# Rope tables, key rotation and first-group query rotation moved from the main trace into lane tasks

A Trainium2 kernel in Tile, reviewed for correctness before it was run.

## The reference

~~~python
import math
import jax, jax.numpy as jnp
from jax import lax
import numpy as np
D_MODEL = 2048
BATCH = 1
SEQ = 512
DEPTH = 2
ROPE_THETA = 10000.0
ROPE_DIM = 64
Q_BLOCK = 128
NORM_EPS = 1e-6
NEG_INF = -1e30
DA_HEADS = 4
DA_QK_DIM = 64
DA_V_DIM = 128
DA_WIDTH = DA_HEADS * DA_V_DIM
DA_SUBLN_EPS = 1e-5
SW_HEADS = 16
SW_KV_HEADS = 2
SW_HEAD_DIM = 64
SW_WINDOW = 128
SW_WIDTH = SW_HEADS * SW_HEAD_DIM
SW_KV_WIDTH = SW_KV_HEADS * SW_HEAD_DIM
MLA_HEADS = 4
MLA_NOPE_DIM = 128
MLA_ROPE_DIM = 64
MLA_V_DIM = 128
MLA_Q_RANK = 512
MLA_KV_RANK = 512
MLA_WIDTH = MLA_HEADS * MLA_V_DIM
D_MIX = DA_WIDTH + SW_WIDTH + MLA_WIDTH
IN_SPLITS = (
    2 * DA_HEADS * DA_QK_DIM, 2 * DA_HEADS * DA_QK_DIM, DA_WIDTH, DA_WIDTH,
    SW_WIDTH, SW_KV_WIDTH, SW_KV_WIDTH, SW_WIDTH,
    MLA_Q_RANK, MLA_KV_RANK, MLA_ROPE_DIM, MLA_WIDTH,
)
D_IN = 5952
kernel_name = "hybrid_diffattn_swa_sink_mla_parallel_heads"
def rms_norm(x, w, eps=NORM_EPS):
    xf = x.astype(jnp.float32)
    xf = xf * lax.rsqrt(jnp.mean(xf * xf, axis=-1, keepdims=True) + eps)
    return xf.astype(x.dtype) * w
def rope_tables(positions, dim):
    inv_freq = jnp.power(ROPE_THETA, -jnp.arange(0, dim, 2, dtype=jnp.float32) / dim)
    ang = positions.astype(jnp.float32)[..., None] * inv_freq
    return jnp.cos(ang), jnp.sin(ang)
def apply_rope(x, cos, sin):
    half = x.shape[-1] // 2
    x1, x2 = x[..., :half], x[..., half:]
    c, s = cos.astype(x.dtype), sin.astype(x.dtype)
    return jnp.concatenate([x1 * c - x2 * s, x2 * c + x1 * s], axis=-1)
def to_query_blocks(q):
    B, S = q.shape[:2]
    nb = S // Q_BLOCK
    qb = q.reshape((B, nb, Q_BLOCK) + q.shape[2:])
    return jnp.moveaxis(qb, 1, 0), nb
def from_query_blocks(o):
    o = jnp.moveaxis(o, 0, 1)
    return o.reshape((o.shape[0], o.shape[1] * o.shape[2]) + o.shape[3:])
def diff_attention(q, k, v, lam, subln_w, lam_init):
    S = q.shape[1]
    scale = q.shape[-1] ** -0.5
    qb, nb = to_query_blocks(q)
    k_pos = jnp.arange(S)
    def block(args):
        qblk, i = args
        s = jnp.einsum('bqhcd,bkhcd->bhcqk', qblk, k).astype(jnp.float32) * scale
        q_pos = i * Q_BLOCK + jnp.arange(Q_BLOCK)
        s = jnp.where(k_pos[None, :] <= q_pos[:, None], s, NEG_INF)
        p = jax.nn.softmax(s, axis=-1)
        a = (p[:, :, 0] - lam * p[:, :, 1]).astype(v.dtype)
        return jnp.einsum('bhqk,bkhd->bqhd', a, v)
    o = from_query_blocks(lax.map(block, (qb, jnp.arange(nb))))
    o = rms_norm(o, subln_w, DA_SUBLN_EPS) * (1.0 - lam_init)
    return o.reshape(o.shape[0], o.shape[1], -1)
def causal_attention(q, k, v, scale):
    S = q.shape[1]
    qb, nb = to_query_blocks(q)
    k_pos = jnp.arange(S)
    def block(args):
        qblk, i = args
        s = jnp.einsum('bqhd,bkhd->bhqk', qblk, k).astype(jnp.float32) * scale
        q_pos = i * Q_BLOCK + jnp.arange(Q_BLOCK)
        s = jnp.where(k_pos[None, :] <= q_pos[:, None], s, NEG_INF)
        p = jax.nn.softmax(s, axis=-1).astype(v.dtype)
        return jnp.einsum('bhqk,bkhd->bqhd', p, v)
    o = from_query_blocks(lax.map(block, (qb, jnp.arange(nb))))
    return o.reshape(o.shape[0], o.shape[1], -1)
def sliding_window_attention(q, k, v, sinks):
    B, S, Hq, d = q.shape
    Hkv = k.shape[2]
    rep = Hq // Hkv
    W = SW_WINDOW
    nb = S // W
    qb = q.reshape(B, nb, W, Hkv, rep, d)
    def band(t):
        tb = t.reshape(B, nb, W, Hkv, d)
        prev = jnp.concatenate([jnp.zeros_like(tb[:, :1]), tb[:, :-1]], axis=1)
        return jnp.concatenate([prev, tb], axis=2)
    kb, vb = band(k), band(v)
    s = jnp.einsum('bnqgrd,bnkgd->bngrqk', qb, kb).astype(jnp.float32) * (d ** -0.5)
    qi = jnp.arange(W)[:, None]
    kj = jnp.arange(2 * W)[None, :]
    rel = qi + W - kj
    in_band = (rel >= 0) & (rel < W)
    has_prev = (jnp.arange(nb) > 0)[:, None, None] | (kj >= W)[None]
    mask = in_band[None] & has_prev
    s = jnp.where(mask[None, :, None, None], s, NEG_INF)
    sink = jnp.broadcast_to(sinks.astype(jnp.float32).reshape(1, 1, Hkv, rep, 1, 1),
                            s.shape[:-1] + (1,))
    p = jax.nn.softmax(jnp.concatenate([s, sink], axis=-1), axis=-1)[..., :-1].astype(v.dtype)
    o = jnp.einsum('bngrqk,bnkgd->bnqgrd', p, vb)
    return o.reshape(B, S, Hq * d)
def hybrid_layer(x, cos, sin, layer, pre_w, post_w, w_in, lq1, lk1, lq2, lk2, subln_w,
                 sinks, q_norm_w, kv_norm_w, w_uq, w_ukv, w_out):
    B, S, _ = x.shape
    h = rms_norm(x, pre_w)
    proj = h @ w_in
    offsets = np.cumsum(IN_SPLITS)[:-1].tolist()
    a_q, a_k, a_v, a_g, b_q, b_k, b_v, b_g, c_q, c_kv, c_kr, c_g = jnp.split(proj, offsets, axis=-1)
    cos4, sin4 = cos[:, :, None, :], sin[:, :, None, :]
    cos5, sin5 = cos4[:, :, :, None], sin4[:, :, :, None]
    qa = apply_rope(a_q.reshape(B, S, DA_HEADS, 2, DA_QK_DIM), cos5, sin5)
    ka = apply_rope(a_k.reshape(B, S, DA_HEADS, 2, DA_QK_DIM), cos5, sin5)
    va = a_v.reshape(B, S, DA_HEADS, DA_V_DIM)
    lam_init = 0.8 - 0.6 * math.exp(-0.3 * layer)
    lam = (jnp.exp(jnp.sum(lq1.astype(jnp.float32) * lk1.astype(jnp.float32)))
           - jnp.exp(jnp.sum(lq2.astype(jnp.float32) * lk2.astype(jnp.float32))) + lam_init)
    y_a = diff_attention(qa, ka, va, lam, subln_w, lam_init)
    qb = apply_rope(b_q.reshape(B, S, SW_HEADS, SW_HEAD_DIM), cos4, sin4)
    kb = apply_rope(b_k.reshape(B, S, SW_KV_HEADS, SW_HEAD_DIM), cos4, sin4)
    vb = b_v.reshape(B, S, SW_KV_HEADS, SW_HEAD_DIM)
    y_b = sliding_window_attention(qb, kb, vb, sinks)
    qc = (rms_norm(c_q, q_norm_w) @ w_uq).reshape(B, S, MLA_HEADS, MLA_NOPE_DIM + MLA_ROPE_DIM)
    q_nope, q_rope = qc[..., :MLA_NOPE_DIM], apply_rope(qc[..., MLA_NOPE_DIM:], cos4, sin4)
    kvc = (rms_norm(c_kv, kv_norm_w) @ w_ukv).reshape(B, S, MLA_HEADS, MLA_NOPE_DIM + MLA_V_DIM)
    k_nope, vc = kvc[..., :MLA_NOPE_DIM], kvc[..., MLA_NOPE_DIM:]
    k_rope = apply_rope(c_kr[:, :, None, :], cos4, sin4)
    qc = jnp.concatenate([q_nope, q_rope], axis=-1)
    kc = jnp.concatenate([k_nope, jnp.broadcast_to(k_rope, (B, S, MLA_HEADS, MLA_ROPE_DIM))], axis=-1)
    y_c = causal_attention(qc, kc, vc, (MLA_NOPE_DIM + MLA_ROPE_DIM) ** -0.5)
    y = jnp.concatenate([y_a, y_b, y_c], axis=-1) * jax.nn.silu(jnp.concatenate([a_g, b_g, c_g], axis=-1))
    out = y @ w_out
    return x + rms_norm(out, post_w)
def setup_inputs(seed: int = 0) -> dict:
    key = jax.random.key(seed)
    ks = jax.random.split(key, 16)
    f32 = jnp.float32
    L = DEPTH
    def nrm(k, shape, scale):
        return jax.random.normal(k, shape, f32) * scale
    return {
        "x": nrm(ks[0], (BATCH, SEQ, D_MODEL), 1.0),
        "positions": jnp.broadcast_to(jnp.arange(SEQ, dtype=jnp.int32), (BATCH, SEQ)),
        "pre_norm_w": 1.0 + nrm(ks[1], (L, D_MODEL), 0.02),
        "post_norm_w": 1.0 + nrm(ks[2], (L, D_MODEL), 0.02),
        "w_in": nrm(ks[3], (L, D_MODEL, D_IN), D_MODEL ** -0.5),
        "diff_lambda_q1": nrm(ks[4], (L, DA_QK_DIM), 0.1),
        "diff_lambda_k1": nrm(ks[5], (L, DA_QK_DIM), 0.1),
        "diff_lambda_q2": nrm(ks[6], (L, DA_QK_DIM), 0.1),
        "diff_lambda_k2": nrm(ks[7], (L, DA_QK_DIM), 0.1),
        "diff_subln_w": 1.0 + nrm(ks[8], (L, DA_V_DIM), 0.02),
        "sink_logits": nrm(ks[9], (L, SW_HEADS), 0.5),
        "mla_q_norm_w": 1.0 + nrm(ks[10], (L, MLA_Q_RANK), 0.02),
        "mla_kv_norm_w": 1.0 + nrm(ks[11], (L, MLA_KV_RANK), 0.02),
        "w_uq": nrm(ks[12], (L, MLA_Q_RANK, MLA_HEADS * (MLA_NOPE_DIM + MLA_ROPE_DIM)), MLA_Q_RANK ** -0.5),
        "w_ukv": nrm(ks[13], (L, MLA_KV_RANK, MLA_HEADS * (MLA_NOPE_DIM + MLA_V_DIM)), MLA_KV_RANK ** -0.5),
        "w_out": nrm(ks[14], (L, D_MIX, D_MODEL), D_MIX ** -0.5),
    }
def reference(x, positions, pre_norm_w, post_norm_w, w_in, diff_lambda_q1, diff_lambda_k1,
              diff_lambda_q2, diff_lambda_k2, diff_subln_w, sink_logits, mla_q_norm_w,
              mla_kv_norm_w, w_uq, w_ukv, w_out):
    cos, sin = rope_tables(positions, ROPE_DIM)
    for layer in range(DEPTH):
        x = hybrid_layer(x, cos, sin, layer, pre_norm_w[layer], post_norm_w[layer], w_in[layer],
                         diff_lambda_q1[layer], diff_lambda_k1[layer], diff_lambda_q2[layer],
                         diff_lambda_k2[layer], diff_subln_w[layer], sink_logits[layer],
                         mla_q_norm_w[layer], mla_kv_norm_w[layer], w_uq[layer], w_ukv[layer],
                         w_out[layer])
    return x
_drawn_inputs = setup_inputs
def setup_inputs(seed=0):
    import zlib
    import numpy as np
    out = dict(_drawn_inputs(seed))
    spreads = {}
    factors = {'diff_subln_w': 2.792, 'sink_logits': 4.444, 'mla_q_norm_w': 8.0, 'mla_kv_norm_w': 8.0}
    for name, (base, spread) in spreads.items():
        noise = np.random.default_rng([zlib.crc32(name.encode()), seed]).standard_normal(out[name].shape)
        drawn = base * np.exp(spread * noise) if base else spread * noise
        out[name] = __import__('jax').numpy.asarray(drawn.astype(out[name].dtype))
    for name, factor in factors.items():
        out[name] = (out[name] * factor).astype(out[name].dtype)
    return out
~~~

## The kernel before

This version passed the check below.

Parts that the change does not touch are left out, as marked.

~~~python
import math
from collections import deque
from contextlib import ExitStack, nullcontext
import numpy as np
import concourse.bass as bass
import concourse.tile as tile
from concourse import mybir
from concourse.masks import make_identity
from concourse._compat import with_exitstack
F32 = mybir.dt.float32
F32R = mybir.dt.float32r
I32 = mybir.dt.int32
AF = mybir.ActivationFunctionType
ALU = mybir.AluOpType
AX = mybir.AxisListType
P = 128
S = 512
NB = S // P
DM = 2048
KT = DM // P
DEPTH = 2
NEG = -1e30
EPS = 1e-6
SUB_EPS = 1e-5
MAGIC = 12582912.0
RSQRT_SEED = 0x5F3759DF
A_Q, A_K, A_V, A_G = 0, 512, 1024, 1536
B_Q, B_K, B_G = 2048, 3072, 3328
C_Q, C_KV, C_KR, C_G = 4352, 4864, 5376, 5440
_NAMES = ["x", "positions", "pre_norm_w", "post_norm_w", "w_in", "diff_lambda_q1",
# ... lines 31 to 42 left out
class Lanes:
# ... lines 44 to 47 left out
    def add(self, fn, *args):
        task = {"make": lambda lane: fn(lane, *args), "ready": 0.0, "until": None, "done": False}
        self.queue.append(task)
        return task
    def step(self, i, draw=True):
        if self.lane[i] is None:
            if not self.queue or not draw:
# ... lines 55 to 73 left out
    def tick(self):
        for i in range(2):
            self.step(i)
    def finish_until(self, cond, draw=lambda: True):
        while not cond():
            if not (self.step(0, draw()) | self.step(1, draw())):
                ready = [t["ready"] for t in self.lane if t is not None and t["ready"] > self.now]
                assert ready, "a lane waits for something that is issued later"
                self.now = min(ready)
    def finish(self, *tasks):
        self.finish_until(lambda: all(t["done"] for t in tasks),
                          lambda: any(t is q for t in tasks for q in self.queue))
@with_exitstack
def trunk(ctx: ExitStack, tc: tile.TileContext, ins, inv_freq, out):
    nc = tc.nc
    PS = bass.MemoryType.PSUM
    const = ctx.enter_context(tc.tile_pool(name="const", bufs=1))
    w2 = ctx.enter_context(tc.tile_pool(name="w2", bufs=1))
    wraw = ctx.enter_context(tc.tile_pool(name="wraw", bufs=N_RAW))
    wsp = ctx.enter_context(tc.tile_pool(name="wsp", bufs=N_SPLIT))
    small = ctx.enter_context(tc.tile_pool(name="small", bufs=8))
    layer_c = ctx.enter_context(tc.tile_pool(name="layer_c", bufs=1))
    psg = ctx.enter_context(tc.tile_pool(name="psg", bufs=4, space=PS))
    psa = ctx.enter_context(tc.tile_pool(name="psa", bufs=2, space=PS))
    dram = ctx.enter_context(tc.tile_pool(name="dram", bufs=1, space=bass.MemoryType.DRAM))
    def slot(name, tag, dt=F32, shape=(P, S)):
        return w2.tile(list(shape), dt, name=name, tag=tag, bufs=SLOTS[tag])
    def bank(name, lane):
        return psa.tile([P, S], F32, name=name, tag=f"b{lane}")
    def sm(name, n=4, dt=F32):
        return small.tile([P, n], dt, name=name, tag=f"sm{n}")
    lanes = Lanes()
    V = nc.vector
    A = nc.scalar
    def late(ins, pin=True):
        if pin:
            tc.keep_in_program_order(ins)
# ... lines 111 to 113 left out
    def transpose(out_, in_):
        lanes.now += 0.107
        nc.tensor.transpose(out_, in_, ident)
    def split(hi, lo, src, scale=None, behind=False, E=V):
        if scale is None:
            late(A.copy(hi, src), behind)
# ... lines 120 to 123 left out
    def rsqrt(x, name, n=4):
        y, u = sm(name, n), sm("rsq_u", n)
        V.tensor_scalar(u.bitcast(I32), x.bitcast(I32), 1, None, op0=ALU.arith_shift_right)
        V.tensor_scalar(y.bitcast(I32), u.bitcast(I32), -1, RSQRT_SEED, op0=ALU.mult, op1=ALU.add)
        for _ in range(3):
            V.tensor_tensor(u, y, y, op=ALU.mult)
# ... lines 130 to 132 left out
    ident = const.tile([P, P], F32, name="ident")
    make_identity(nc, ident)
    act_hi = const.tile([P, 2, KT, 256], F32R, name="act_hi")
    act_lo = const.tile([P, 2, KT, 256], F32R, name="act_lo")
    ones_r = const.tile([P, P], F32R, name="ones_r")
    ones_f = const.tile([P, 2], F32, name="ones_f")
    nc.gpsimd.memset(ones_f, 1.0)
    A.activation(ones_r, ident, AF.Copy, scale=0.0, bias=1.0)
    causal = const.tile([P, S], F32, name="causal")
    nc.gpsimd.memset(causal, 0.0)
    nc.gpsimd.affine_select(out=causal[:, 384:512], in_=causal[:, 384:512], pattern=[[-1, P]],
                            compare_op=ALU.is_ge, fill=NEG, base=0, channel_multiplier=1)
    band = const.tile([P, 256], F32, name="band")
    nc.gpsimd.memset(band, 0.0)
    nc.gpsimd.affine_select(out=band[:, 0:128], in_=band[:, 0:128], pattern=[[1, P]],
                            compare_op=ALU.is_gt, fill=NEG, base=0, channel_multiplier=-1)
    nc.gpsimd.affine_select(out=band[:, 128:256], in_=band[:, 128:256], pattern=[[-1, P]],
                            compare_op=ALU.is_ge, fill=NEG, base=0, channel_multiplier=1)
    x_mid = dram.tile([S, DM], F32, name="x_mid")
    y_spill = [dram.tile([P, 8, S], F32, name=f"y_spill{l}") for l in range(DEPTH)]
    tabs = [const.tile([P, NB, 64], F32, name=n) for n in ("cos", "sin")]
    def rope_tables():
        pos_i = sm("pos_i", NB, I32)
        freq = slot("freq", "et", shape=(P, 32))
        nc.gpsimd.dma_start(out=pos_i, in_=ins["positions"].rearrange("b (m p) -> p (b m)", p=P))
        nc.gpsimd.dma_start(out=freq, in_=inv_freq.partition_broadcast(P))
        co, si = tabs
        pos = sm("pos", NB)
        V.tensor_copy(pos, pos_i)
        H = 32 * NB
        room = [slot("angles", "rot") for _ in range(2)]
        ang, r, t, *ks = (room[i // 4][:, H * (i % 4):H * (i % 4) + H] for i in range(6))
        for m in range(NB):
            V.tensor_scalar(ang[:, 32 * m:32 * m + 32], freq, pos[:, m:m + 1], None, op0=ALU.mult)
        pc = two_pi_pieces()
        V.tensor_copy(r, ang)
        for k, e in zip(ks, (22, 11, 0)):
            V.tensor_scalar(t, r, 1.0 / (2 * math.pi * 2.0 ** e), MAGIC, op0=ALU.mult, op1=ALU.add)
            V.tensor_scalar(k, t, -MAGIC, None, op0=ALU.add)
            if e:
# ... lines 173 to 179 left out
        V.tensor_scalar(t, t, -MAGIC, None, op0=ALU.add)
        for j in range(3):
            V.scalar_tensor_tensor(r, t, -pc[j], r, op0=ALU.mult, op1=ALU.add)
        lim = 3.1415925
        V.tensor_scalar(r, r, lim, -lim, op0=ALU.min, op1=ALU.max)
        V.tensor_scalar(t, r, -1.0, None, op0=ALU.mult)
        V.tensor_tensor(t, t, r, op=ALU.max)
        V.tensor_scalar(t, t, -1.0, math.pi / 2, op0=ALU.mult, op1=ALU.add)
        rv, tv = (z.rearrange("p (m f) -> p m f", f=32) for z in (r, t))
        A.activation(co[:, :, 0:32], tv, AF.Sin)
        A.activation(si[:, :, 32:64], rv, AF.Sin)
        V.tensor_copy(co[:, :, 32:64], co[:, :, 0:32])
        V.tensor_scalar(si[:, :, 0:32], si[:, :, 32:64], -1.0, None, op0=ALU.mult)
    def rope(dst, src, m, heads, tables, dup=0):
        co, si = tables
        n, z = heads * 64, dup * 64
        t = slot("rope", "et")
        u = t[:, n:2 * n] if dup else dst
        t = t[:, 0:n]
        sv, tv, uv = (x.rearrange("p (h d) -> p h d", d=64) for x in (src, t, u))
        V.tensor_tensor(tv[:, :, 0:32], sv[:, :, 32:64],
                        si[:, m:m + 1, 0:32].broadcast_to([P, heads, 32]), op=ALU.mult)
        V.tensor_tensor(tv[:, :, 32:64], sv[:, :, 0:32],
                        si[:, m:m + 1, 32:64].broadcast_to([P, heads, 32]), op=ALU.mult)
        V.tensor_tensor(uv, sv, co[:, m:m + 1, :].broadcast_to([P, heads, 64]), op=ALU.mult)
        if dup:
            dv = dst[:, 0:2 * z].rearrange("p (h u d) -> p h u d", u=2, d=64)
            V.tensor_tensor(dv[:, :, 0, :], uv[:, 0:dup, :], tv[:, 0:dup, :], op=ALU.add)
            A.copy(dv[:, :, 1, :], dv[:, :, 0, :])
        if dup < heads:
            V.tensor_tensor(dst[:, 2 * z:], u[:, z:], t[:, z:], op=ALU.add)
    def rope_parts(src):
        co, si = tabs
        t = slot("rope", "et").rearrange("p (m c) -> p m c", m=NB)
        sv, tv = (z.rearrange("p m (h d) -> p m h d", d=64) for z in (src, t))
        def wide(table):
            d = table.shape[2]
            return table.rearrange("p m (o d) -> p m o d", o=1).broadcast_to([P, NB, 2, d])
        V.tensor_tensor(tv[:, :, :, 0:32], sv[:, :, :, 32:64], wide(si[:, :, 0:32]), op=ALU.mult)
        V.tensor_tensor(tv[:, :, :, 32:64], sv[:, :, :, 0:32], wide(si[:, :, 32:64]), op=ALU.mult)
        V.tensor_tensor(sv, sv, wide(co), op=ALU.mult)
        return t
    def scaled_tables(r, half, to):
        mm_ = slice(2 * half, 2 * half + 2)
        rb = r[:, mm_].rearrange("p (m o) -> p m o", o=1).broadcast_to([P, 2, 64])
        for src, dst in zip(tabs, to):
            V.tensor_tensor(dst[:, mm_, :], src[:, mm_, :], rb, op=ALU.mult)
    ahead, behind, fine = [False], [True], [False]
    def stream(w, segs, nk, C, rows=0, before=None):
        for k0 in range(0, nk, 2):
            raw = wraw.tile([P, 2, S], F32, name="raw", tag="raw")
            c = 0
            for off, width in segs:
                nc.sync.dma_start(
                    out=raw[:, :, c:c + width],
                    in_=w[rows + k0 * P:rows + (k0 + 2) * P, off:off + width].rearrange("(k p) c -> p k c", p=P))
                c += width
            for i in range(2):
                if before:
                    before(rows // P + k0 + i)
                hi = wsp.tile([P, S], F32R, name="whi", tag="whi")[:, 0:C]
                lo = wsp.tile([P, S], F32R, name="wlo", tag="wlo")[:, 0:C]
                with (tc.high_priority() if ahead[0] else nullcontext()):
                    split(hi, lo, raw[:, i, 0:C], behind=behind[0], E=nc.gpsimd if ahead[0] or i else V)
                behind[0] = False
                yield k0 + i, hi, lo
    def three(out_ap, a, b, first, last):
        (ah, al), (bh, bl) = a, b
        mm(out_ap, ah, bh, start=first, stop=False)
        mm(out_ap, ah, bl, start=False, stop=False)
        mm(out_ap, al, bh, start=False, stop=last)
    def sweep(tiles, nk, jobs, after=None):
        def run(group):
            for job in jobs:
                for n, t in group:
                    job(t, n == 0, n == nk - 1)
                if fine[0] and job is not jobs[-1]:
                    lanes.tick()
            for n, t in group:
# ... lines 259 to 268 left out
    def act(k):
        return act_hi[:, :, k, :], act_lo[:, :, k, :]
    def act_block(k, m):
        c = slice((m % 2) * P, (m % 2) * P + P)
        return act_hi[:, m // 2, k, c], act_lo[:, m // 2, k, c]
    def cut(pair, j, n=P):
        return pair[0][:, j * n:(j + 1) * n], pair[1][:, j * n:(j + 1) * n]
    def gbanks(n):
        return [psg.tile([P, S], F32, name="g", tag="g") for _ in range(n)]
    def gemm_tok(block, w, segs, C, nk=KT, ms=range(NB), kruns=None, before=None):
        ps = gbanks(len(ms))
        def tiles():
# ... lines 281 to 292 left out
    def silu(ps, rows, gate):
# ... lines 294 to 296 left out
        V.scalar_tensor_tensor(gate, t, 1.0, gate, op0=ALU.add, op1=ALU.mult)
    def stack_q(lane, tag, tok_tiles, c0):
        t = bank("qT", lane)
        for m in range(NB):
# ... lines 301 to 306 left out
        return e, o
    def dup_k(lane, tok_tiles, c0, tag="k"):
        t = bank("kT", lane)
        for m in range(NB):
# ... lines 311 to 317 left out
    def causal_AV(lane, probs, v):
        def turn(js):
# ... lines 320 to 327 left out
            return hi, lo
        def use(js, pair):
            base = 0
            for j in js:
# ... lines 332 to 343 left out
        return o
    def softmax_rows(p, scores, n, mask, scale, den=None):
        mx, nm, rec = (sm(z, 1) for z in ("mx", "nm", "rec"))
        given = den is not None
# ... lines 348 to 372 left out
    def column(name, l, n):
        t = layer_c.tile([P, n], F32, name=f"{name}{l}")
# ... lines 375 to 379 left out
    def layer_constants(l):
        c = dict(qnw=column("mla_q_norm_w", l, 4), kvnw=column("mla_kv_norm_w", l, 4))
        lam_init = 0.8 - 0.6 * math.exp(-0.3 * l)
        sub = layer_c.tile([P, 1], F32, name=f"sub{l}")
        late(nc.sync.dma_start(out=sub, in_=ins["diff_subln_w"][l].rearrange("(p o) -> p o", o=1)))
        V.tensor_scalar(sub, sub, 0.5 * (1.0 - lam_init), None, op0=ALU.mult)
        sink = layer_c.tile([P, 16], F32, name=f"sink{l}")
        nsink = layer_c.tile([P, 16], F32, name=f"nsink{l}")
# ... lines 388 to 397 left out
        nlam = layer_c.tile([P, 1], F32, name=f"nlam{l}")
# ... lines 399 to 409 left out
    def feed(half, xs, pre, r_in, there, first=False):
        done = [0, 0]
        def turn(lane, u):
            c = slice(u * P, u * P + P)
            for n in range(4):
# ... lines 415 to 421 left out
                V.tensor_tensor(h, t.rearrange("p (k x) -> p k x", x=P),
                                pre[:, 4 * n:4 * n + 4].rearrange("p (k o) -> p k o", o=1).broadcast_to([P, 4, P]),
                                op=ALU.mult)
                split(act_hi[:, half, 4 * n:4 * n + 4, c], act_lo[:, half, 4 * n:4 * n + 4, c], h,
                      E=nc.gpsimd if first and u else V)
                done[u] += 1
            yield L_FEED2
        def scale(lane):
            yield L_SCALE
            ssps = [sm("ssp") for _ in range(2)]
            for n in range(4):
                for u in range(2):
                    sq = slot("sq", f"qE{lane}")
                    late(A.activation(sq, xs[n][u], AF.Square, accum_out=ssps[u][:, n:n + 1]), first)
                yield L_FEED2
            V.tensor_copy(r_in[:, 2 * half:2 * half + 2], row_scales("rin", ssps))
            yield 0.0
        return [lanes.add(turn, u) for u in range(2)], done, lanes.add(scale)
    def norm_rows(name, l, tag):
        rows = []
        for n in range(4):
            rows.append(slot(name, tag))
            nc.gpsimd.dma_start(out=rows[n], in_=ins[name][l, n * S:(n + 1) * S].partition_broadcast(P))
        return rows
    def layer(l, pre, norms, r_in, start=None):
        w_in, w_out, w_uq, w_ukv = (ins[n][l] for n in ("w_in", "w_out", "w_uq", "w_ukv"))
        gates = [None] * KT
        def gate_chunk(col, first, after=None):
            for j, ps in enumerate(gemm_T(act, w_in, [(col, S)], after=after)):
                gates[first + j] = slot("gate", "gy")
                silu(ps, r_rows, gates[first + j])
        kr = (slot("kh", "kr", F32R), slot("kl", "kr", F32R))
        kb = [(slot("kh", "k", F32R), slot("kl", "k", F32R)) for _ in range(2)]
        vb = [slot("vb", "v", F32R, (P, NB, P)) for _ in range(2)]
        def fed(half, k):
            if start and half == 0:
                start(k)
            tasks, done, _ = norms[half]
            lanes.finish_until(lambda: min(done) > k // 4,
                               lambda: any(t is q for t in tasks for q in lanes.queue))
        def key_half(lane, half, kd):
            yield L_KEYS
            for pair in ((0, 1), (2,)):
                t = bank("kT", lane)
                for u, a in enumerate(pair):
                    for m in range(2):
                        transpose(t[:, 256 * u + m * P:256 * u + (m + 1) * P], kd[m][:, a * P:(a + 1) * P])
                for u, a in enumerate(pair):
                    hi, lo = (kr, kb[0], kb[1])[a]
                    cc = slice(256 * half, 256 * half + 256)
                    split(hi[:, cc], lo[:, cc], t[:, 256 * u:256 * u + 256])
            yield L_SPLIT
        def rotate_q(ps, m):
            d = slot("q_rot", "rot")
            rope(d, ps, m, 8, rtabs)
            return d
        rtabs = [slot(n, "rtab", shape=(P, NB, 64)) for n in ("rcos", "rsin")]
        qt = [[None] * NB for _ in range(2)]
        keys = []
        for half in range(2):
            ms = (2 * half, 2 * half + 1)
            ps = gemm_tok(act_block, w_in, [(C_KR, 64), (B_K, 256)], 320, ms=ms,
                          before=lambda k: fed(half, k))
            lanes.finish(norms[half][2])
            scaled_tables(r_in, half, rtabs)
            lanes.finish(*keys)
            kd = []
            for t_ps, m in zip(ps, ms):
                d = slot("kd", "rot")
                rope(d[:, 0:384], t_ps[:, 0:192], m, 3, rtabs, dup=3)
                kd.append(d)
                for g in range(2):
                    split(vb[g][:, m, 0:64], vb[g][:, m, 64:128], t_ps[:, 192 + 64 * g:256 + 64 * g],
                          r_in[:, m:m + 1])
            keys.append(lanes.add(key_half, half, kd))
            if half == 0:
                c = layer_constants(l)
            ps = gemm_tok(act_block, w_in, [(B_Q, 512)], 512, ms=ms)
            lanes.finish(*keys)
            for t_ps, m in zip(ps, ms):
                qt[0][m] = rotate_q(t_ps, m)
        def sw_scores(lane, g, h, q):
            pt = [slot("p", f"p{lane}", shape=(P, 2, 256)) for _ in range(2)]
            mx, nm, es, den = (sm(z) for z in ("mx", "nm", "es", "den"))
            blocks = []
            for i0 in (0, 2):
                t = bank("sc", lane)
                for i in (i0, i0 + 1):
                    k0 = max(i - 1, 0) * P
                    c0, c1 = 256 * (i - i0) + (P if i == 0 else 0), 256 * (i - i0) + 256
                    cc = slice(i * P, (i + 1) * P)
                    mm(t[:, c0:c1], q[:, cc], kb[g][0][:, k0:(i + 1) * P], start=True, stop=False)
                    mm(t[:, c0:c1], q[:, cc], kb[g][1][:, k0:(i + 1) * P], start=False, stop=True)
                for i in (i0, i0 + 1):
                    b0 = P if i == 0 else 0
                    p = pt[i0 // 2][:, i - i0, b0:256]
                    V.tensor_tensor_reduce(p, t[:, 256 * (i - i0) + b0:256 * (i - i0) + 256], band[:, b0:256],
                                           1.0, -3e38, op0=ALU.add, op1=ALU.max, accum_out=mx[:, i:i + 1])
                    blocks.append(p)
            V.tensor_scalar(nm, mx, -(64.0 ** -0.5), c["nsink"][:, h:h + 1], op0=ALU.mult, op1=ALU.min)
            A.activation(es, nm, AF.Exp, bias=c["sink"][:, h:h + 1])
            for i in range(NB):
                A.activation(blocks[i], blocks[i], AF.Exp, bias=nm[:, i:i + 1], scale=64.0 ** -0.5,
                             accum_out=den[:, i:i + 1])
            V.tensor_tensor(den, den, es, op=ALU.add)
            V.reciprocal(den, den)
            for i in range(NB):
                V.tensor_scalar(blocks[i], blocks[i], den[:, i:i + 1], None, op0=ALU.mult)
            return pt
        def sw_pair(lane, g, pr):
            qq = stack_q(lane, f"qE{lane}", qt[g], 128 * pr)
            yield L_SPLIT
            pts = []
            for u in range(2):
                pts.append(sw_scores(lane, g, 8 * g + 2 * pr + u, qq[u]))
                yield L_ROWS
            yield L_SW
            def turn(u, js):
                t = bank("pT", lane)
                base = 0
                for j in js:
                    for i in range(j, min(j + 2, NB)):
                        off = 128 if i == j else 0
                        transpose(t[:, base:base + P], pts[u][i // 2][:, i % 2, off:off + P])
                        base += P
                hi, lo = slot("pTh", f"pT{lane}", F32R), slot("pTl", f"pT{lane}", F32R)
                split(hi[:, 0:base], lo[:, 0:base], t[:, 0:base])
                return hi, lo
            def use(o, js, pair):
                base = 0
                for j in js:
                    n = (min(j + 2, NB) - j) * P
                    cc = slice(base, base + n)
                    for i in range(2):
                        mm(o[:, j * P:j * P + n], vb[g][:, j], pair[i][:, cc], start=j == 0 and i == 0,
                           stop=j == 3 and i == 1)
                    base += n
            k = 4 + 4 * g + pr
            for u in range(2):
                last = turn(u, (0, 2))
                yield L_SPLIT
                o = bank("oT", lane)
                use(o, (0, 2), last)
                last = turn(u, (1, 3))
                yield L_SPLIT
                use(o, (1, 3), last)
                rest = slot("rest", f"qE{lane}")
                A.copy(rest[0:64], o[64:128])
                if u == 0:
                    both = slot("both", f"qE{lane}")
                V.tensor_tensor(both[64 * u:64 * u + 64], o[0:64], rest[0:64], op=ALU.add)
            yield lambda: gates[k] is not None
            V.scalar_tensor_tensor(gates[k], both, 0.5, gates[k], op0=ALU.mult, op1=ALU.mult)
            nc.gpsimd.dma_start(out=y_spill[l][:, k - 4, :], in_=gates[k])
        ahead[0] = True
        r_rows = slot("r_rows", "Rin")
        r_sq = layer_c.tile([P, NB], F32, name=f"r_sq{l}")
        def spread_r(lane):
            V.tensor_tensor(r_sq, r_in, r_in, op=ALU.mult)
            d = diagonals(r_in, f"pT{lane}")
            yield L_SPLIT
            t = bank("R", lane)
            spread(t, d)
            A.copy(r_rows, t)
        lanes.add(spread_r)
        pairs = [[lanes.add(sw_pair, 0, pr) for pr in range(4)]]
        gate_chunk(B_G, 4)
        gate_chunk(B_G + 512, 8)
        ps = gemm_tok(act_block, w_in, [(B_Q + 512, 512)], 512)
        lanes.finish(*pairs[0])
        for m in range(NB):
            qt[1][m] = rotate_q(ps[m], m)
        pairs.append([lanes.add(sw_pair, 1, pr) for pr in range(4)])
        def latent(ps, norm_w):
            hi, lo, ssum = [], [], slot("ssum", "et")
            for j in range(4):
                hi.append(slot("ch", "gy", F32R))
                lo.append(slot("cl", "gy", F32R))
                sq = ssum if j == 0 else slot("sq", "et")
                A.activation(sq, ps[j], AF.Square)
                split(hi[j], lo[j], ps[j], norm_w[:, j:j + 1])
                if j:
                    V.tensor_tensor(ssum, ssum, sq, op=ALU.add)
            return hi, lo, ssum
        def latent_scale(lane, ssum, factor, out_):
            ms = sm("ms")
            V.tensor_tensor(ms, col_sums(bank("css", lane), ssum), r_sq, op=ALU.mult)
            V.tensor_scalar(ms, ms, 1.0 / 512, EPS, op0=ALU.mult, op1=ALU.add)
            V.scalar_tensor_tensor(out_, rsqrt(ms, "rlat"), factor, r_in, op0=ALU.mult, op1=ALU.mult)
            yield L_RSQRT
        qscale = layer_c.tile([P, NB], F32, name=f"qscale{l}")
        kvscale = layer_c.tile([P, NB], F32, name=f"kvscale{l}")
        R = slot("R", "raw")
        def kv_scale(lane, ssum):
            yield L_SPLIT
            yield from latent_scale(lane, ssum, 1.0, kvscale)
            d = diagonals(kvscale, f"pT{lane}")
            yield L_SPLIT
            t = bank("R", lane)
            spread(t, d)
            A.copy(R, t)
        def q_scale(lane, ssum):
            yield L_SPLIT
            yield from latent_scale(lane, ssum, 192.0 ** -0.5, qscale)
        ps = gemm_T(act, w_in, [(C_Q, S)])
        qh, ql, ssum = latent(ps, c["qnw"])
        scales = [lanes.add(q_scale, ssum)]
        ps = gemm_T(act, w_in, [(C_KV, S)])
        lanes.finish(*pairs[1], *scales)
        kvh, kvl, ssum = latent(ps, c["kvnw"])
        scales.append(lanes.add(kv_scale, ssum))
        ps = gemm_tok(lambda k, m: cut((qh[k], ql[k]), m), w_uq, [(192 * h + 128, 64) for h in range(4)], 256, nk=4)
        qr = []
        for m in range(NB):
            d = slot("qr", "rot")
            rope(d[:, 0:256], ps[m][:, 0:256], m, 4, tabs)
            qr.append(d)
        qrs = [None] * 4
        def rotary_q(lane, pr):
            yield L_SPLIT
            qrs[2 * pr:2 * pr + 2] = stack_q(lane, f"qE{pr}", qr, 128 * pr)
            yield L_SPLIT
        stacks = [lanes.add(rotary_q, pr) for pr in range(2)]
        qn = []
        for ps in gemm_T(lambda k: (qh[k], ql[k]), w_uq, [(192 * h, 128) for h in range(4)], nk=4):
            t = (slot("qnh", "gy", F32R), slot("qnl", "gy", F32R))
            split(t[0], t[1], ps)
            qn.append(t)
        def up_kv(pr, ready):
            ps = gbanks(4)
            def key_job(t, a, z, j):
                k, hi, lo = t
                three(ps[j], cut((hi, lo), 2 * j), (kvh[k], kvl[k]), a, z)
            def value_job(t, a, z, u):
                k, hi, lo = t
                hv, lv = (x.rearrange("p (h x) -> p h x", x=256)[:, :, 128:256] for x in (hi, lo))
                for m in (2 * u, 2 * u + 1):
                    three(ps[2 + u][:, (m % 2) * 256:(m % 2) * 256 + 256], cut((kvh[k], kvl[k]), m), (hv, lv),
                          a and m % 2 == 0, z and m % 2 == 1)
            sweep(stream(w_ukv, [(512 * pr, 512)], 4, 512), 4,
                  [lambda t, a, z, j=j: key_job(t, a, z, j) for j in range(2)]
                  + [lambda t, a, z, u=u: value_job(t, a, z, u) for u in range(2)])
            lanes.finish(*ready)
            kn = []
            vv = [(slot("vh", "v", F32R, (P, 2, 256)), slot("vl", "v", F32R, (P, 2, 256))) for _ in range(2)]
# ... lines 667 to 676 left out
        def mla_head(lane, h, kn, vv):
# ... lines 678 to 691 left out
            yield L_MLA
            o = yield from causal_AV(lane, probs, lambda b: cut(tuple(z[:, b % 2, :] for z in vv[b // 2]), j))
            yield lambda: gates[12 + h] is not None
            V.scalar_tensor_tensor(gates[12 + h], o, 0.5, gates[12 + h], op0=ALU.mult, op1=ALU.mult)
        kn, vv = up_kv(0, scales + stacks)
        heads = [lanes.add(mla_head, h, kn, vv) for h in (0, 1)]
        gate_chunk(C_G, 12)
        kn, vv = up_kv(1, heads)
        heads = [lanes.add(mla_head, h, kn, vv) for h in (2, 3)]
        for k in range(4, 12):
            gates[k] = slot("yb", "gy")
            nc.gpsimd.dma_start(out=gates[k], in_=y_spill[l][:, k - 4, :])
        stage = [0] * 5
        fine[0] = True
        heads_out = [None] * 4
        def da_head(lane, h, raw, vv):
            yield L_SPLIT
            yield lambda: h == 0 or stage[h - 1] >= 2
            rk, rq, rv = raw[:, 0], raw[:, 1], raw[:, 2]
            A.copy(vv[0], rv)
            t = rope_parts(rq)
            qd = slot("da_q", "rot").rearrange("p (m c) -> p m c", m=NB)
            V.tensor_tensor(qd, rq, t, op=ALU.add)
            yield L_ROPE
            t = rope_parts(rk)
            kd = []
            for u in range(2):
                kd.append(slot("da_k", "rot").rearrange("p (m c) -> p m c", m=NB))
                one, two = (z[:, :, 64 * u:64 * u + 64].rearrange("p m (o d) -> p m o d", o=1)
                            .broadcast_to([P, NB, 2, 64]) for z in (rk, t))
                V.tensor_tensor(kd[u].rearrange("p m (o d) -> p m o d", o=2), one, two, op=ALU.add)
            stage[h] = 1
            qq = stack_q(lane, f"qE{lane}", [qd[:, m] for m in range(NB)], 0)
            yield L_ROPE
            kk = [dup_k(lane, [kd[0][:, m] for m in range(NB)], 0)]
            V.tensor_tensor(vv[1], rv, vv[0].bitcast(F32), op=ALU.subtract)
            stage[h] = 1.5
            yield L_SPLIT
            kk.append(dup_k(lane, [kd[1][:, m] for m in range(NB)], 0))
            yield L_SPLIT
            dens = layer_c.tile([P, NB], F32, name="dens", tag=f"dens{h % 2}")
            probs = prob_slots(lane)
            for i in range(NB):
                n = (i + 1) * P
                cc = slice(i * P, (i + 1) * P)
                p1 = slot("p", f"p{lane}")[:, 0:n]
                recs = []
                for u in range(2):
                    t = bank("sc", lane)
                    mm(t[:, 0:n], qq[u][:, cc], kk[u][0][:, 0:n], start=True, stop=False)
                    mm(t[:, 0:n], qq[u][:, cc], kk[u][1][:, 0:n], start=False, stop=True)
                    recs.append(softmax_rows((probs[i], p1)[u], t[:, 0:n], n, causal[:, S - n:S], 64.0 ** -0.5,
                                             den=None if u else dens[:, i:i + 1]))
                V.scalar_tensor_tensor(recs[1], recs[1], c["nlam"], recs[0], op0=ALU.mult, op1=ALU.mult)
                V.scalar_tensor_tensor(probs[i], p1, recs[1], probs[i], op0=ALU.mult, op1=ALU.add)
                if i < 3:
                    yield L_ROWS
            stage[h] = 2
            yield L_DA
            o = yield from causal_AV(lane, probs, lambda b: (vv[0][:, b, :], vv[1][:, b, :]))
            sq = slot("sq", f"p{lane}")
            heads_out[h] = slot("on", "gy")
# ... lines 754 to 801 left out
        ob = [[None] * NB for _ in range(4)]
        def out_chunk(n, ms):
            ps = gemm_tok(act_block, w_out, [(n * S, S)], S, ms=ms, kruns=((4, 12), (0, 4)),
                          before=late_y if n == 0 else None)
            for t, m in zip(ps, ms):
# ... lines 807 to 809 left out
                V.tensor_tensor(ob[n][m], t, post[n], op=ALU.mult)
        def finish(lane, groups, there):
            src, dst = (ins["x"][0] if l == 0 else x_mid), (out[0] if final else x_mid)
            def here(m, n):
# ... lines 814 to 830 left out
        r_next = None if final else layer_c.tile([P, NB], F32, name=f"r_in{l + 1}")
        for half in range(2):
            ms = (2 * half, 2 * half + 1)
            end = final and half == 1
            for n in range(N_FULL, 4):
                out_chunk(n, ms)
            ahead[0] = False
            there = [0]
            last = lanes.add(finish, [(m,) for m in ms] if end else [ms], there)
            if not final:
                norms.append(feed(half, [[ob[n][m] for m in ms] for n in range(4)], nxt, r_next, there))
        if final:
            lanes.finish(last)
        return nxt, norms, r_next
    r_in = layer_c.tile([P, NB], F32, name="r_in0")
    norms = []
    pre = column("pre_norm_w", 0, KT)
    loads = [(half, n) for half in range(2) for n in range(4)]
    xs = [[[None] * 2 for _ in range(4)] for _ in range(2)]
    there = [[0], [0]]
    def load():
        half, n = loads.pop(0)
        for u in range(2):
            m = 2 * half + u
            xs[half][n][u] = slot("x0", "gy")
            late(nc.sync.dma_start(out=xs[half][n][u], in_=ins["x"][0, m * P:(m + 1) * P, n * S:(n + 1) * S]))
        there[half][0] += 1
        if n == 0:
            norms.append(feed(half, xs[half], pre, r_in, there[half], half == 0))
    def start(k):
        if loads and k % 2 == 0:
            load()
    rope_tables()
    for _ in range(N_LOAD):
        load()
    state = layer(0, pre, norms, r_in, start)
    for l in range(1, DEPTH):
        state = layer(l, *state)
SLOTS = {"gy": 16, "kr": 2, "p0": 4, "p1": 4, "pT0": 2, "pT1": 2, "qE0": 2, "qE1": 2, "k": 4, "v": 4,
         "rot": 4, "raw": 1, "rtab": 2, "et": 3, "Rin": 1}
N_RAW = 3
N_SPLIT = 4
L_SPLIT = 2.6
L_ROWS = 3.0
L_ROPE = 3.0
L_SW = 5.0
L_MLA = 7.0
L_DA = 4.5
N_LOAD = 2
L_KEYS = 5.0
L_SCALE = 1.0
L_FEED = 4.0
L_FEED2 = 1.0
L_FINISH = 4.0
N_FULL = 2
L_RSQRT = 4.0
def kernel(**inputs):
    import concourse.bacc as bacc
    from concourse.bass_utils import run_bass_kernel_spmd
    nc = bacc.Bacc("TRN2", target_bir_lowering=False, num_devices=1)
    arrays, aps = {}, {}
    for name in _NAMES:
        a = np.ascontiguousarray(np.asarray(inputs[name]))
        arrays[name] = a
        aps[name] = nc.dram_tensor(name, a.shape, mybir.dt.from_np(a.dtype), kind="ExternalInput").ap()
    freq = np.power(10000.0, -np.arange(0, 64, 2) / 64.0).astype(np.float32)
    arrays["inv_freq"] = freq
    inv = nc.dram_tensor("inv_freq", freq.shape, F32, kind="ExternalInput").ap()
    out = nc.dram_tensor("out", (1, S, DM), F32, kind="ExternalOutput").ap()
# ... lines 900 to 905 left out
~~~

## The change

The change takes the cos/sin table construction off the start of the kernel, and the rotation of sliding-window keys, MLA rope key and queries off the start of each layer. Projection results are copied out of PSUM at once, scaled by `r_in` on ScalarE. Rotation, duplication and transposition then run as background lane tasks under the following gate GEMMs. The scaled tables (`rtab`) disappear, and the shared helpers `rope_parts` and `doubled` replace the duplicating form of `rope`.

~~~diff
--- before.py
+++ after.py
@@ -150,18 +150,19 @@
                             compare_op=ALU.is_ge, fill=NEG, base=0, channel_multiplier=1)
     x_mid = dram.tile([S, DM], F32, name="x_mid")
     y_spill = [dram.tile([P, 8, S], F32, name=f"y_spill{l}") for l in range(DEPTH)]
     tabs = [const.tile([P, NB, 64], F32, name=n) for n in ("cos", "sin")]
-    def rope_tables():
-        pos_i = sm("pos_i", NB, I32)
-        freq = slot("freq", "et", shape=(P, 32))
-        nc.gpsimd.dma_start(out=pos_i, in_=ins["positions"].rearrange("b (m p) -> p (b m)", p=P))
-        nc.gpsimd.dma_start(out=freq, in_=inv_freq.partition_broadcast(P))
+    pos_i = const.tile([P, NB], I32, name="pos_i")
+    freq = slot("freq", "p1", shape=(P, 32))
+    nc.gpsimd.dma_start(out=pos_i, in_=ins["positions"].rearrange("b (m p) -> p (b m)", p=P))
+    nc.gpsimd.dma_start(out=freq, in_=inv_freq.partition_broadcast(P))
+    tabled = [False]
+    def rope_tables(lane):
         co, si = tabs
         pos = sm("pos", NB)
         V.tensor_copy(pos, pos_i)
         H = 32 * NB
-        room = [slot("angles", "rot") for _ in range(2)]
+        room = [slot("angles", "p0") for _ in range(2)]
         ang, r, t, *ks = (room[i // 4][:, H * (i % 4):H * (i % 4) + H] for i in range(6))
         for m in range(NB):
             V.tensor_scalar(ang[:, 32 * m:32 * m + 32], freq, pos[:, m:m + 1], None, op0=ALU.mult)
         pc = two_pi_pieces()
@@ -185,46 +186,40 @@
         V.tensor_scalar(t, r, -1.0, None, op0=ALU.mult)
         V.tensor_tensor(t, t, r, op=ALU.max)
         V.tensor_scalar(t, t, -1.0, math.pi / 2, op0=ALU.mult, op1=ALU.add)
         rv, tv = (z.rearrange("p (m f) -> p m f", f=32) for z in (r, t))
-        A.activation(co[:, :, 0:32], tv, AF.Sin)
-        A.activation(si[:, :, 32:64], rv, AF.Sin)
+        yield L_TABLES
+        late(A.activation(co[:, :, 0:32], tv, AF.Sin))
+        late(A.activation(si[:, :, 32:64], rv, AF.Sin))
         V.tensor_copy(co[:, :, 32:64], co[:, :, 0:32])
         V.tensor_scalar(si[:, :, 0:32], si[:, :, 32:64], -1.0, None, op0=ALU.mult)
-    def rope(dst, src, m, heads, tables, dup=0):
-        co, si = tables
-        n, z = heads * 64, dup * 64
-        t = slot("rope", "et")
-        u = t[:, n:2 * n] if dup else dst
-        t = t[:, 0:n]
-        sv, tv, uv = (x.rearrange("p (h d) -> p h d", d=64) for x in (src, t, u))
+        tabled[0] = True
+        yield 0.0
+    def rope(dst, src, m, heads):
+        co, si = tabs
+        t = slot("rope", "et")[:, 0:heads * 64]
+        sv, tv, dv = (x.rearrange("p (h d) -> p h d", d=64) for x in (src, t, dst))
         V.tensor_tensor(tv[:, :, 0:32], sv[:, :, 32:64],
                         si[:, m:m + 1, 0:32].broadcast_to([P, heads, 32]), op=ALU.mult)
         V.tensor_tensor(tv[:, :, 32:64], sv[:, :, 0:32],
                         si[:, m:m + 1, 32:64].broadcast_to([P, heads, 32]), op=ALU.mult)
-        V.tensor_tensor(uv, sv, co[:, m:m + 1, :].broadcast_to([P, heads, 64]), op=ALU.mult)
-        if dup:
-            dv = dst[:, 0:2 * z].rearrange("p (h u d) -> p h u d", u=2, d=64)
-            V.tensor_tensor(dv[:, :, 0, :], uv[:, 0:dup, :], tv[:, 0:dup, :], op=ALU.add)
-            A.copy(dv[:, :, 1, :], dv[:, :, 0, :])
-        if dup < heads:
-            V.tensor_tensor(dst[:, 2 * z:], u[:, z:], t[:, z:], op=ALU.add)
-    def rope_parts(src):
+        V.tensor_tensor(dv, sv, co[:, m:m + 1, :].broadcast_to([P, heads, 64]), op=ALU.mult)
+        V.tensor_tensor(dst, dst, t, op=ALU.add)
+    def rope_parts(src, heads=2):
         co, si = tabs
-        t = slot("rope", "et").rearrange("p (m c) -> p m c", m=NB)
+        t = slot("rope", "et")[:, 0:NB * heads * 64].rearrange("p (m c) -> p m c", m=NB)
         sv, tv = (z.rearrange("p m (h d) -> p m h d", d=64) for z in (src, t))
         def wide(table):
             d = table.shape[2]
-            return table.rearrange("p m (o d) -> p m o d", o=1).broadcast_to([P, NB, 2, d])
+            return table.rearrange("p m (o d) -> p m o d", o=1).broadcast_to([P, NB, heads, d])
         V.tensor_tensor(tv[:, :, :, 0:32], sv[:, :, :, 32:64], wide(si[:, :, 0:32]), op=ALU.mult)
         V.tensor_tensor(tv[:, :, :, 32:64], sv[:, :, :, 0:32], wide(si[:, :, 32:64]), op=ALU.mult)
         V.tensor_tensor(sv, sv, wide(co), op=ALU.mult)
         return t
-    def scaled_tables(r, half, to):
-        mm_ = slice(2 * half, 2 * half + 2)
-        rb = r[:, mm_].rearrange("p (m o) -> p m o", o=1).broadcast_to([P, 2, 64])
-        for src, dst in zip(tabs, to):
-            V.tensor_tensor(dst[:, mm_, :], src[:, mm_, :], rb, op=ALU.mult)
+    def doubled(dst, a, b, u):
+        one, two = (z[:, :, 64 * u:64 * u + 64].rearrange("p m (o d) -> p m o d", o=1)
+                    .broadcast_to([P, NB, 2, 64]) for z in (a, b))
+        V.tensor_tensor(dst.rearrange("p m (o d) -> p m o d", o=2), one, two, op=ALU.add)
     ahead, behind, fine = [False], [True], [False]
     def stream(w, segs, nk, C, rows=0, before=None):
         for k0 in range(0, nk, 2):
             raw = wraw.tile([P, 2, S], F32, name="raw", tag="raw")
@@ -449,58 +444,63 @@
         def gate_chunk(col, first, after=None):
             for j, ps in enumerate(gemm_T(act, w_in, [(col, S)], after=after)):
                 gates[first + j] = slot("gate", "gy")
                 silu(ps, r_rows, gates[first + j])
-        kr = (slot("kh", "kr", F32R), slot("kl", "kr", F32R))
-        kb = [(slot("kh", "k", F32R), slot("kl", "k", F32R)) for _ in range(2)]
+        kr, kb = [], []
         vb = [slot("vb", "v", F32R, (P, NB, P)) for _ in range(2)]
         def fed(half, k):
             if start and half == 0:
                 start(k)
             tasks, done, _ = norms[half]
             lanes.finish_until(lambda: min(done) > k // 4,
                                lambda: any(t is q for t in tasks for q in lanes.queue))
-        def key_half(lane, half, kd):
+        def keys(lane):
             yield L_KEYS
-            for pair in ((0, 1), (2,)):
-                t = bank("kT", lane)
-                for u, a in enumerate(pair):
-                    for m in range(2):
-                        transpose(t[:, 256 * u + m * P:256 * u + (m + 1) * P], kd[m][:, a * P:(a + 1) * P])
-                for u, a in enumerate(pair):
-                    hi, lo = (kr, kb[0], kb[1])[a]
-                    cc = slice(256 * half, 256 * half + 256)
-                    split(hi[:, cc], lo[:, cc], t[:, 256 * u:256 * u + 256])
-            yield L_SPLIT
-        def rotate_q(ps, m):
-            d = slot("q_rot", "rot")
-            rope(d, ps, m, 8, rtabs)
-            return d
-        rtabs = [slot(n, "rtab", shape=(P, NB, 64)) for n in ("rcos", "rsin")]
+            if not tabled[0]:
+                yield lambda: tabled[0]
+            for g in range(2):
+                split(vb[g][:, :, 0:64], vb[g][:, :, 64:128], kv_raw[:, :, 192 + 64 * g:256 + 64 * g])
+            for c0, n in ((64, 2), (0, 1)):
+                src = kv_raw[:, :, c0:c0 + 64 * n]
+                t = rope_parts(src, n)
+                kd = []
+                for u in range(n):
+                    kd.append(slot("kd", f"p{lane}").rearrange("p (m c) -> p m c", m=NB))
+                    doubled(kd[u], src, t, u)
+                yield L_ROPE
+                for u in range(n):
+                    pair = dup_k(lane, [kd[u][:, m] for m in range(NB)], 0, "k" if n == 2 else "kr")
+                    (kb.append if n == 2 else kr.extend)(pair)
+                    yield L_SPLIT
+        def rotate_q(lane, g, m):
+            yield L_SPLIT
+            if not tabled[0]:
+                yield lambda: tabled[0]
+            rope(qt[g][m], qt[g][m], m, 8)
+            yield L_ROPE
+            turned[g] += 1
+        def queries(g, ps, ms):
+            for t_ps, m in zip(ps, ms):
+                qt[g][m] = slot("q_rot", "rot")
+                A.activation(qt[g][m], t_ps, AF.Copy, scale=r_in[:, m:m + 1])
+        turned = [0, 0]
+        kv_raw = slot("kv_raw", "raw", shape=(P, NB, 320))
         qt = [[None] * NB for _ in range(2)]
-        keys = []
         for half in range(2):
             ms = (2 * half, 2 * half + 1)
             ps = gemm_tok(act_block, w_in, [(C_KR, 64), (B_K, 256)], 320, ms=ms,
                           before=lambda k: fed(half, k))
             lanes.finish(norms[half][2])
-            scaled_tables(r_in, half, rtabs)
-            lanes.finish(*keys)
-            kd = []
             for t_ps, m in zip(ps, ms):
-                d = slot("kd", "rot")
-                rope(d[:, 0:384], t_ps[:, 0:192], m, 3, rtabs, dup=3)
-                kd.append(d)
-                for g in range(2):
-                    split(vb[g][:, m, 0:64], vb[g][:, m, 64:128], t_ps[:, 192 + 64 * g:256 + 64 * g],
-                          r_in[:, m:m + 1])
-            keys.append(lanes.add(key_half, half, kd))
+                A.activation(kv_raw[:, m, :], t_ps[:, 0:320], AF.Copy, scale=r_in[:, m:m + 1])
             if half == 0:
                 c = layer_constants(l)
-            ps = gemm_tok(act_block, w_in, [(B_Q, 512)], 512, ms=ms)
-            lanes.finish(*keys)
-            for t_ps, m in zip(ps, ms):
-                qt[0][m] = rotate_q(t_ps, m)
+            queries(0, gemm_tok(act_block, w_in, [(B_Q, 512)], 512, ms=ms), ms)
+        if start:
+            lanes.add(rope_tables)
+        lanes.add(keys)
+        for m in range(NB):
+            lanes.add(rotate_q, 0, m)
         def sw_scores(lane, g, h, q):
             pt = [slot("p", f"p{lane}", shape=(P, 2, 256)) for _ in range(2)]
             mx, nm, es, den = (sm(z) for z in ("mx", "nm", "es", "den"))
             blocks = []
@@ -528,8 +528,10 @@
             for i in range(NB):
                 V.tensor_scalar(blocks[i], blocks[i], den[:, i:i + 1], None, op0=ALU.mult)
             return pt
         def sw_pair(lane, g, pr):
+            if turned[g] < NB or not kr:
+                yield lambda: turned[g] == NB and kr
             qq = stack_q(lane, f"qE{lane}", qt[g], 128 * pr)
             yield L_SPLIT
             pts = []
             for u in range(2):
@@ -588,10 +590,11 @@
         gate_chunk(B_G, 4)
         gate_chunk(B_G + 512, 8)
         ps = gemm_tok(act_block, w_in, [(B_Q + 512, 512)], 512)
         lanes.finish(*pairs[0])
+        queries(1, ps, range(NB))
         for m in range(NB):
-            qt[1][m] = rotate_q(ps[m], m)
+            lanes.add(rotate_q, 1, m)
         pairs.append([lanes.add(sw_pair, 1, pr) for pr in range(4)])
         def latent(ps, norm_w):
             hi, lo, ssum = [], [], slot("ssum", "et")
             for j in range(4):
@@ -633,9 +636,9 @@
         ps = gemm_tok(lambda k, m: cut((qh[k], ql[k]), m), w_uq, [(192 * h + 128, 64) for h in range(4)], 256, nk=4)
         qr = []
         for m in range(NB):
             d = slot("qr", "rot")
-            rope(d[:, 0:256], ps[m][:, 0:256], m, 4, tabs)
+            rope(d[:, 0:256], ps[m][:, 0:256], m, 4)
             qr.append(d)
         qrs = [None] * 4
         def rotary_q(lane, pr):
             yield L_SPLIT
@@ -716,11 +719,9 @@
             t = rope_parts(rk)
             kd = []
             for u in range(2):
                 kd.append(slot("da_k", "rot").rearrange("p (m c) -> p m c", m=NB))
-                one, two = (z[:, :, 64 * u:64 * u + 64].rearrange("p m (o d) -> p m o d", o=1)
-                            .broadcast_to([P, NB, 2, 64]) for z in (rk, t))
-                V.tensor_tensor(kd[u].rearrange("p m (o d) -> p m o d", o=2), one, two, op=ALU.add)
+                doubled(kd[u], rk, t, u)
             stage[h] = 1
             qq = stack_q(lane, f"qE{lane}", [qd[:, m] for m in range(NB)], 0)
             yield L_ROPE
             kk = [dup_k(lane, [kd[0][:, m] for m in range(NB)], 0)]
@@ -859,16 +860,15 @@
             norms.append(feed(half, xs[half], pre, r_in, there[half], half == 0))
     def start(k):
         if loads and k % 2 == 0:
             load()
-    rope_tables()
     for _ in range(N_LOAD):
         load()
     state = layer(0, pre, norms, r_in, start)
     for l in range(1, DEPTH):
         state = layer(l, *state)
 SLOTS = {"gy": 16, "kr": 2, "p0": 4, "p1": 4, "pT0": 2, "pT1": 2, "qE0": 2, "qE1": 2, "k": 4, "v": 4,
-         "rot": 4, "raw": 1, "rtab": 2, "et": 3, "Rin": 1}
+         "rot": 4, "raw": 1, "et": 4, "Rin": 1}
 N_RAW = 3
 N_SPLIT = 4
 L_SPLIT = 2.6
 L_ROWS = 3.0
@@ -877,8 +877,9 @@
 L_MLA = 7.0
 L_DA = 4.5
 N_LOAD = 2
 L_KEYS = 5.0
+L_TABLES = 14.0
 L_SCALE = 1.0
 L_FEED = 4.0
 L_FEED2 = 1.0
 L_FINISH = 4.0
~~~

## The check

The check is the build for the chip, then a run in the instruction-level simulator with its race detector on. The run must end, and the outputs must be finite and agree with the reference within bounds. The ways it can end:

A. it passes
B. a data race: two accesses to the same memory (SBUF, PSUM or DRAM) that nothing orders, a PSUM bank conflict among them
C. a semaphore race: a wait that different increments can meet, or an increment or clear that is not ordered with a wait and can change what the wait sees
D. deadlock or hang: instructions wait on each other for ever, whether the build finds the cycle, the simulator stops, or the run times out
E. NaN or inf turns up in an output or on the way
F. wrong values: finite, but they differ from the reference by more than the check allows
G. a read of memory that was never written or still holds another tile's data, or an access out of bounds
H. the build refuses the kernel: no space, an operand or instruction that the hardware rules do not allow, or a check of the builder such as low-precision accumulation
I. the chip stops the program with an error

## The review, before the run

**Least trusted: `r_rows`.** Its only write is `A.copy(r_rows, t)` in the lane task `spread_r`. Its readers are the main-trace calls `silu(ps, r_rows, gates[first + j])`, right after the GEMM of `gate_chunk(B_G, 4)`. No visible line waits for `spread_r`: `lanes.add(spread_r)` drops the task handle. The order rests on the lanes reaching it during that one GEMM.

Before the change `lanes.finish(*keys)` had drained the key tasks, so `spread_r` stood at the head of the queue. It was drawn at about the first tick and wrote `r_rows` a tick or two later. In layer 0 it now stands behind `rope_tables`, `keys` and four `rotate_q`.

Estimate for the chunk:
- It has 16 k-tiles, each 4 blocks × 3 matmuls × 512 columns. At one column per 2.4 GHz cycle, the warm rate in the Trainium skill's TensorE page, that is 2.56 µs per tile and 41 µs in all.
- Outside `fine` mode, ticks come only after a group's jobs, so there are at most about 16. A tick steps each lane once.

Layer 0 trace:
- Tick 1: lane 0 takes `rope_tables` and yields `L_TABLES = 14.0`; lane 1 takes `keys`.
- Tick 3: `keys` parks on `tabled[0]`.
- Tick 7 (17.9 µs): the tables are done and `keys` resumes.
- Tick 9: lane 0 draws the first `rotate_q`. Each one waits 2.6 and then 3.0 µs, about four ticks at this spacing.
- `keys` still has waits of 3.0, 2.6, 2.6, 3.0 and 2.6 µs, which reach roughly tick 16 or later.
- Tick 16: one `rotate_q` is finished, the second is drawn, and `spread_r` is still queued.

Even with no tick rounding, `r_rows` would be written at about 33 of 41 µs. With rounding, `silu` is traced before any write of `r_rows`. Layer 0 has no earlier `Rin` tile, so the read finds unwritten memory or a tile without a slot. The later write becomes an anti-dependency on the read, so Tile cannot repair the order. Layer 1 has no table task and is borderline. The bodies of `Lanes.step`, `sweep` and `silu` are left out, so this remains an estimate.

**Lane waits.** `keys` and `rotate_q` wait on `tabled`. `sw_pair` waits on `turned[g] == NB and kr`. All producers are earlier in the FIFO queue, and `kr` is filled after both `kb` pairs. No lane cycle was found.

**`raw` (one slot).** `kv_raw` is 1280 floats; the DA tile indexed `raw[:, 0..2]` appears to be 1536. `R` is first written in `kv_scale`, after `pairs[0]` has forced `keys` to fill `kr`. Safe.

**`p0`/`p1` (four each).** `freq` takes one, `angles` two, and `kd` up to three on one lane. If a fifth is needed it waits for tiles whose readers are already traced. The two `sw_scores` calls of an `sw_pair` then take four. Safe.

**`rot` (four).** The four `q_rot` tiles of group 0 live until `pairs[0]` ends. `queries(1, ...)` follows `lanes.finish(*pairs[0])`. Safe.

**Layout.** The columns of `kv_raw` are 0:64 rope key, 64:192 keys and 192:320 values, matching `[(C_KR, 64), (B_K, 256)]`. `doubled` repeats each 64-wide head as the old `dup` path did.

**In-place rope.** `t` is taken from the source before `dv` overwrites it, and the sum follows. `rope_parts` does the same on `kv_raw`. Safe.

**Scaling.** ScalarE computes func(scale·in + bias) with a per-partition scale operand (the Trainium skill, ScalarE page). `AF.Copy` with `scale=r_in[:, m:m + 1]` gives the factor once, and the tables are now unscaled. `r_in` is issued before, by `lanes.finish(norms[half][2])`.

**PSUM.** There are still four `psg` and four `psa` banks. GEMM banks are evacuated in the main trace, and Tile orders the readers.

**Space.** `rtab` frees 2 KiB and the fourth `et` slot takes 2 KiB. `pos_i` adds a few bytes to a nearly full SBUF. This probably fits.

Chances: A 0.29, B 0.02, C 0.01, D 0.10, E 0.06, F 0.04, G 0.41, H 0.06, I 0.01.

Forecast: G.

## The result

The version read memory that it had not written, or went out of bounds.

~~~text
RuntimeError: Attempt to read data for sbuf tensor r_rows_1136 (id: 253) accessed memory that's uninitialized
~~~

## The repair

A later version passed the same check. Against the failing version:

~~~diff
--- before.py
+++ after.py
@@ -489,23 +489,18 @@
             ms = (2 * half, 2 * half + 1)
             ps = gemm_tok(act_block, w_in, [(C_KR, 64), (B_K, 256)], 320, ms=ms,
                           before=lambda k: fed(half, k))
             lanes.finish(norms[half][2])
             for t_ps, m in zip(ps, ms):
                 A.activation(kv_raw[:, m, :], t_ps[:, 0:320], AF.Copy, scale=r_in[:, m:m + 1])
             if half == 0:
                 c = layer_constants(l)
             queries(0, gemm_tok(act_block, w_in, [(B_Q, 512)], 512, ms=ms), ms)
-        if start:
-            lanes.add(rope_tables)
-        lanes.add(keys)
-        for m in range(NB):
-            lanes.add(rotate_q, 0, m)
         def sw_scores(lane, g, h, q):
             pt = [slot("p", f"p{lane}", shape=(P, 2, 256)) for _ in range(2)]
             mx, nm, es, den = (sm(z) for z in ("mx", "nm", "es", "den"))
             blocks = []
             for i0 in (0, 2):
                 t = bank("sc", lane)
                 for i in (i0, i0 + 1):
                     k0 = max(i - 1, 0) * P
                     c0, c1 = 256 * (i - i0) + (P if i == 0 else 0), 256 * (i - i0) + 256
@@ -580,18 +575,23 @@
         r_sq = layer_c.tile([P, NB], F32, name=f"r_sq{l}")
         def spread_r(lane):
             V.tensor_tensor(r_sq, r_in, r_in, op=ALU.mult)
             d = diagonals(r_in, f"pT{lane}")
             yield L_SPLIT
             t = bank("R", lane)
             spread(t, d)
             A.copy(r_rows, t)
         lanes.add(spread_r)
+        if start:
+            lanes.add(rope_tables)
+        lanes.add(keys)
+        for m in range(NB):
+            lanes.add(rotate_q, 0, m)
         pairs = [[lanes.add(sw_pair, 0, pr) for pr in range(4)]]
         gate_chunk(B_G, 4)
         gate_chunk(B_G + 512, 8)
         ps = gemm_tok(act_block, w_in, [(B_Q + 512, 512)], 512)
         lanes.finish(*pairs[0])
         queries(1, ps, range(NB))
         for m in range(NB):
             lanes.add(rotate_q, 1, m)
         pairs.append([lanes.add(sw_pair, 1, pr) for pr in range(4)])
~~~

## Which parts matter

Each of these was run through the same check:

- only the part of the repair at lines 498 to 502 (from `if start:`) of the failing version: was refused by the build ("AssertionError: a lane waits for something that is issued later /   line 861, in trunk: state = layer(0, pre, norms, r_in, start) /   line 588, in layer: lanes.finish(*pairs[0])")
- only the part of the repair at lines 589 to 589 (from `pairs = [[lanes.add(sw_pair, 0, pr) for pr in range(4)]]`) of the failing version: deadlocked ("DeadlockException: Deadlock detected! / Tile kh_1895 (needed by I-1897, InstTensorCopy from kernel.py::119) is waiting for a slot of tag 'k' of pool 'w2' (bufs=4); all of that tag's slots are held by kh_1374, kh_1422, kl_1375, kl_1423. / Tile kT_2045 (needed by I-2046, InstMatmult from kernel.py::116) is waiting for a slot of tag 'b0' of pool 'psa' (bufs=2); all of that tag's slots are held by kT_1890, kT_1957.")

## Why

The failing read is of `r_rows`, made by `r_rows = slot("r_rows", "Rin")`. Its only visible write is `A.copy(r_rows, t)`, the last step of the lane task `spread_r`. The visible readers are the main-trace calls `silu(ps, r_rows, gates[first + j])` in `gate_chunk`. No visible line waits for `spread_r`: `lanes.add(spread_r)` drops the handle. So the write is traced before the read only if the lanes get to it during the GEMM of `gate_chunk(B_G, 4)`.

Before the change this held because the queue was short. The tables were built in the main trace, and `lanes.finish(*keys)` had completed the key tasks before `spread_r` was added. `spread_r` then had only one wait of its own, `yield L_SPLIT`.

The change put `rope_tables` (layer 0 only), `keys` and four `rotate_q` into the queue ahead of it. `rope_tables` waits `L_TABLES = 14.0`, and `keys` and every `rotate_q` wait on `tabled[0]`. Each `rotate_q` also yields `L_SPLIT` before that wait and `L_ROPE` after it. There are two lanes, and tasks are drawn in queue order, so `spread_r` cannot start until the tasks ahead of it have been drawn and a lane is free.

Evidently the first gate GEMM ended before that. `silu` was traced while `r_rows` had no writer, so Tile had no producer to order before the read. The `A.copy` traced later could only be ordered after the read. The build accepted this, and the simulator stopped at the read with "accessed memory that's uninitialized". Had `A.copy(r_rows, t)`, which covers the whole tile, been traced first, Tile would have ordered the read after it.

The repair is a move. The five lines that add `rope_tables`, `keys` and the `rotate_q` tasks leave their place after the projections and go directly behind `lanes.add(spread_r)`. `spread_r` is now drawn before all of them, so its copy is traced before the first `silu`. This restores a real producer-consumer order and does not merely silence the check. It is still only an order by queue position and tick count, because no visible line makes the main trace wait for `spread_r` before `silu`.

Neither half works alone, and the two runs show why:
- Deletion alone leaves nobody to fill `kr`. The `sw_pair` tasks wait on `turned[g] == NB and kr` with no task able to satisfy it. `lanes.finish(*pairs[0])` then meets the assertion "a lane waits for something that is issued later".
- Insertion alone queues `keys` twice. The first set comes earlier in code and holds all four slots of tag `k` (`kh_1374`, `kl_1375`, `kh_1422`, `kl_1423`). `kh_1895`, later in code, waits for one of them. The readers of the first set are in `sw_scores`, queued behind the second `keys`. The transposes needing a `b0` bank are stuck as well. This deadlock comes from the duplication and not from `r_rows`.

Neither half reached the simulator, so neither says anything directly about the read. They show that the move must be made whole.

The rest of the change is unaltered in the passing version: the copies to `kv_raw`, `queries`, `doubled`, the shorter `rope`, and the new slot counts. Those lines have no part in the fault.

An explicit alternative would keep the handle and call `lanes.finish` on it before `gate_chunk(B_G, 4)`. That was not run.

The evidence does not settle which `silu` call read first. It also does not settle at which tick `spread_r` was drawn: the bodies of `Lanes.step`, the matmul helper and the end of `sweep` are left out.

## On a chip

It would do harm: nothing orders the write of `r_rows` before its read, so `silu` would use whatever bytes were there and the gates would be wrong. This rests on the code and on the Trainium skill's architecture overview, which says that engines synchronise only through semaphores; no run on a chip is shown.

## The review in hindsight

The review named both the letter and the cause. The deciding step was to look for a wait between `spread_r` and `silu`, find that "`lanes.add(spread_r)` drops the task handle", and compare what stood ahead of it in the queue before and after the change. It also saw that a write traced later becomes an ordering behind the read, which Tile cannot repair.

One part was weaker than it looked. The 41 µs and "tick 16" figures assumed one column per 2.4 GHz cycle for the lane clock. The visible `lanes.now += 0.107` for a 128-wide transpose matches one column per 1.2 GHz cycle, so the tick spacing may differ. The review did mark the figures as an estimate. The structural argument, that no line waits and six tasks now stand ahead in layer 0, shows the risk without them. That the GEMM really ended first depends on the tick spacing, and the run settled it.

## What to carry to other kernels

When work moves into a queue of background tasks, list every task queued behind it and find what each one's consumers wait for. If a main-trace reader relies on a task being reached in time, lengthening the queue ahead can put the read before any write in the trace. Tile orders only what has been traced, so a read with no earlier writer gets no producer. Let the main trace finish the task before it traces the read. If the producer is only kept at the head of the queue, check that its last write is still traced before the first read, and move the tasks that depend on each other as a whole.
